# A change to a kernel

A Trainium2 kernel in Tile. Each change is traced through the code before it is run; then its result is given, and at the end why.

## The inputs

From the reference program:

~~~python
D_MODEL = 1024
BATCH = 1
SEQ = 512
DEPTH = 1
GRID_W = 64
CTX_LEN = 256
HG_HEADS = 4
HG_HEAD_DIM = 128
HG_WIDTH = HG_HEADS * HG_HEAD_DIM
DN_HEADS = 4
DN_HEAD_DIM = 128
DN_WIDTH = DN_HEADS * DN_HEAD_DIM
MIX_WIDTH = HG_WIDTH + DN_WIDTH
HG_CHUNK = 32
DN_CHUNK = 64
CONV_SIZE = 3
N_GROUPS = 4
EXPERTS_PER_GROUP = 4
N_EXPERTS = N_GROUPS * EXPERTS_PER_GROUP
TOP_K_IN_GROUP = 2
EXPERT_FF = 512
NORM_EPS = 1e-6
IN_SPLITS = [HG_WIDTH] * 5 + [DN_WIDTH] * 4 + [DN_HEADS] * 4
IN_COLS = sum(IN_SPLITS)
DEPTH_2 = 2
HEAD_DIM = 64
ROPE_THETA = 10000.0
Q_BLOCK = 128
EPS = 1e-6
N_MOD = 6
DIFF_HEADS = 4
DIFF_QK_DIM = HEAD_DIM
DIFF_V_DIM = 2 * HEAD_DIM
GQA_Q_HEADS = 8
GQA_KV_HEADS = 2
GQA_GROUP = GQA_Q_HEADS // GQA_KV_HEADS
ATTN_IN = DIFF_HEADS * (4 * DIFF_QK_DIM + DIFF_V_DIM) + (GQA_Q_HEADS + 2 * GQA_KV_HEADS) * HEAD_DIM
ATTN_OUT = DIFF_HEADS * DIFF_V_DIM + GQA_Q_HEADS * HEAD_DIM
SGU_DIM = D_MODEL
SGU_GROUPS = 4
SGU_CHUNK = 128
FFN_DIM = 2816
CONV_W = 3
def setup_inputs(seed=0):
    out = dict(first_inputs(seed))
    for name, value in second_inputs(seed + 1).items():
        if name != "x":
            out[name + "_2"] = value
    return out
def setup_inputs(seed=0):
    import zlib
    import numpy as np
    out = dict(_drawn_inputs(seed))
    spreads = {}
    factors = {'ctx': 3.984,
     'c_ctx': 6.634,
     'norm1_w': 7.722,
     'norm2_w': 6.238,
     'hg_norm_w': 8.0,
     'dn_norm_w': 8.0,
     'b_group': 8.0,
     'b_expert': 29.238,
     'final_norm_w': 2.741,
     'diff_lq1_2': 22.328,
     'diff_lq2_2': 3.477,
     'diff_lk2_2': 2.988,
     'diff_subln_2': 13.068,
     'gqa_q_norm_2': 8.0,
     'gqa_k_norm_2': 8.0,
     'sgu_b_s_2': 7.483,
     'ffn_conv_b_2': 19.026,
     'ffn_norm_2': 3.804,
     'diff_lk1_2': 8.0,
     'sgu_v_norm_2': 6.918}
    for name, (base, spread) in spreads.items():
        noise = np.random.default_rng([zlib.crc32(name.encode()), seed]).standard_normal(out[name].shape)
        drawn = base * np.exp(spread * noise) if base else spread * noise
        out[name] = jnp.asarray(drawn.astype(out[name].dtype))
    for name, factor in factors.items():
        out[name] = (out[name] * factor).astype(out[name].dtype)
    return out
~~~

## The kernel

This version passes the check below. Parts that the changes do not touch are left out, as marked.

~~~python
import math
from contextlib import ExitStack, contextmanager
from itertools import chain
import numpy as np
import concourse.bass as bass
import concourse.tile as tile
from concourse.bass import ds
from concourse import mybir
F32 = mybir.dt.float32
F32R = mybir.dt.float32r
BF16 = mybir.dt.bfloat16
I32 = mybir.dt.int32
# ... lines 13 to 16 left out
AX = mybir.AxisListType
PSUM = bass.MemoryType.PSUM
P = 128
D = 1024
KD = 8
T = 512
# ... lines 23 to 25 left out
def const_arrays():
    cst = {}
    cst["ident"] = np.eye(P, dtype=np.float32)
# ... lines 29 to 41 left out
    for k, v in cst.items():
        v = v.reshape(P, -1)
        names[k] = (off, v.shape[1])
        cols.append(v)
        off += v.shape[1]
    return names, np.ascontiguousarray(np.concatenate(cols, axis=1), dtype=np.float32)
CST_NAMES, CST = const_arrays()
def rope_tables():
    inv = (np.float32(10000.0) ** (-np.arange(16, dtype=np.float32) / np.float32(16))).astype(np.float32)
    tok = np.arange(T)
    ang = np.concatenate([(tok // 64)[:, None].astype(np.float32) * inv,
                          (tok % 64)[:, None].astype(np.float32) * inv], axis=1).astype(np.float32)
    cos, sin = np.cos(ang), np.sin(ang)
    toks = lambda a: a.reshape(4, P, -1).transpose(1, 0, 2)
    return np.concatenate([toks(a).reshape(P, -1) for a in (np.repeat(cos, 2, axis=1), sin, -sin)], axis=1)
# ... lines 57 to 75 left out
SB = np.ascontiguousarray(SM.sum(axis=1)[:, :7].reshape(P, -1))
SM = np.ascontiguousarray(SM[:, :, 2:7].reshape(P, -1))
VEC_ROWS = [
    ("c", 8), ("c_ctx", 8), ("c_2", 8), ("c_ctx_2", 8), ("norm1_w", 8), ("norm2_w", 8),
    ("final_norm_w", 8), ("mix_norm_2", 16), ("ffn_norm_2", 16), ("final_norm_2", 8),
    ("b_mod", 48), ("ada_b_2", 96), ("dn_conv_w", 108), ("ffn_conv_b_2", 88), ("ffn_conv_w_2", 264), ("sgu_b_s_2", 4),
# ... lines 82 to 88 left out
def vec_layout(inputs):
    return np.concatenate([np.asarray(inputs[n]).reshape(-1, P) for n, _ in VEC_ROWS]).T
def feature_major(a):
    return np.asarray(a)[0].T.reshape(KD, P, -1).transpose(1, 0, 2)
def router_layout(inputs):
# ... lines 94 to 97 left out
    b = np.concatenate([np.asarray(inputs[n]).reshape(1, -1) for n in ("b_group", "b_expert")], axis=1)
    return w.reshape(P, -1), b
def in_turn(parts, most, every, fill=None, newest=False):
    parts, active, turn, more = iter(parts), [], 0, True
    while active or more:
        if more and len(active) < most and turn % every == 0 or not active:
            part = next(parts, None)
            more = part is not None
            if more:
                active.append(part)
# ... lines 108 to 111 left out
        next(fill or iter(()), None)
    for _ in fill or ():
        pass
# ... lines 115 to 119 left out
def half_speed(steps):
    for _ in steps:
# ... lines 122 to 124 left out
class Kern:
    def __init__(self, ctx, tc, aps):
        self.tc, self.nc, self.aps = tc, tc.nc, aps
# ... lines 128 to 130 left out
        self.sp = pool("sp", 2)
        self.ps = pool("ps", 3, space=PSUM)
# ... lines 133 to 155 left out
    def pool(self, name, bufs=1, **k):
        return self.scope.enter_context(self.tc.tile_pool(name=name, bufs=bufs, side=self.side, **k))
# ... lines 158 to 164 left out
    def consts(self):
        nc = self.nc
        cst = self.cp.tile([P, CST.shape[1]], F32, name="cst")
        self.ident = cst[:, 0:P]
# ... lines 169 to 181 left out
    def router(self):
        nc = self.nc
        self.wr = self.cp.tile([P, KD, 32], F32, name="wr")
        nc.sync.dma_start(self.wr, self.aps["wr"].rearrange("p (k c) -> p k c", c=32))
# ... lines 186 to 193 left out
    def vectors(self):
        self.vflat = self.cp.tile([P, VEC_COLS], F32, name="vec")
        for cols in (slice(0, 32), slice(32, VEC_COLS)):
            self.nc.sync.dma_start(self.vflat[:, cols], self.aps["vec"][:, cols])
            yield
    def vec(self, name, a=0, b=None):
        o = VEC_OFF[name]
        rows = dict(VEC_ROWS)[name]
        return self.vflat[:, o + a:o + (rows if b is None else b)]
    def silu_cols(self, name, name2):
        nc = self.nc
        cc = self.cp.tile([P, KD, 32], F32, name="cc_" + name)
        nc.vector.memset(cc, 0.0)
        for j, nme in enumerate((name, name2)):
            if nme:
                nc.scalar.activation(cc[:, :, j], self.vec(nme), AF.Silu)
        return cc
    def matvec_steps(self, cc, w, bias, out, chunks, pool=None, bufs=2, mm=False):
        nc = self.nc
        todo = iter([(ch, half) for ch in chunks for half in range(2)])
        def load():
            ch, half = next(todo, (0, None))
            if half is None:
                return None
            raw = (pool or self.wp).tile([P, 2048], F32, name="wraw", bufs=bufs).rearrange("p (k c) -> p k c", c=512)
            self.loaded = nc.sync.dma_start(raw, w[half * 512:half * 512 + 512, ch * 512:ch * 512 + 512]
                                            .rearrange("(k p) c -> p k c", p=P))
            return raw
        raws = [load() for _ in range(bufs)]
        yield
        for ch in chunks:
            bank = lambda shape: self.mmp.tile(shape, F32, name="mm") if mm else \
                self.ps.tile(shape, F32, name="aux", tag="aux")
            pt = bank([P, 512])
            for half in range(2):
                raw = raws.pop(0)
                for k in range(4):
                    nc.tensor.matmul(pt[32 * k:32 * k + 32, :], cc[:, half * 4 + k, :], raw[:, k, :],
                                     start=half == 0, stop=half == 1, tile_position=(0, 32 * k))
                raws.append(load())
            ev = self.sp.tile([P, T], F32, name="sq", tag=f"sq{T}", bufs=3)
            nc.scalar.copy(ev, pt)
            yield
            tr = bank([P, 4, P])
            for s in range(4):
                nc.tensor.transpose(tr[:, s, :], ev[:, s * P:s * P + P], self.ident)
            red = self.sp.tile([P, 4, 2], F32, name="mred")
            nc.vector.tensor_reduce(red, tr.rearrange("p s (g r) -> p s r g", r=32)[:, :, 0:2, :],
                                    axis=AX.X, op=ALU.add)
            nc.vector.tensor_add(out[:, ch * 4:ch * 4 + 4, :], red,
                                 bias[:, ch * 4:ch * 4 + 4].unsqueeze(2).to_broadcast([P, 4, 2]))
# ... lines 245 to 252 stand in the diff
                                  .rearrange("(k p) c -> p k c", p=P))
                for k in range(nk):
                    c = cc[:, k0 + k, 0:1]
                    if k0 + k == 0:
# ... lines 257 to 269 stand in the diff
        accs = accs or []
        if k == 0:
            acc = pool.tile([P, t], F32, name="ssum", tag=f"ssum{t}", bufs=1)
            nc.scalar.activation(acc, src, AF.Square)
            return [acc]
        if k < few or ts.start in (None, 0):
            sq = pool.tile([P, t], F32, name="sq", tag=f"sq{t}", bufs=9 - few)
        if k < few:
            nc.scalar.activation(sq, src, AF.Square)
            nc.gpsimd.tensor_add(accs[0], accs[0], sq)
            return accs
        if ts.start in (None, 0):
            accs = accs + [sq]
        nc.scalar.activation(accs[k - few + 1][:, ts], src, AF.Square)
        return accs
    def msq(self, accs, j0, nt, eps=EPS):
        nc = self.nc
        m = len(accs)
        p = self.ps.tile([P, nt, m], F32, name="aux", tag="aux")
        for i, a in enumerate(accs):
            for j in range(nt):
                nc.tensor.matmul(p[:, j, i:i + 1], a[:, (j0 + j) * P:(j0 + j + 1) * P], self.ones[:, 0:1],
                                 start=True, stop=True)
        r = self.sp.tile([P, nt], F32, name="rrt", bufs=4)
        nc.vector.tensor_reduce(r, p, axis=AX.X, op=ALU.add)
        nc.vector.tensor_scalar(r, r, 1.0 / D, eps, op0=ALU.mult, op1=ALU.add)
        return r
    def pow_half(self, r):
        self.nc.gpsimd.tensor_tensor(r, r, self.mhalf[:, :r.shape[-1]], op=ALU.pow)
    def spread(self, r):
        nt = r.shape[1]
        b = self.ps.tile([P, nt, P], F32, name="aux", tag="aux")
        for j in range(nt):
            self.nc.tensor.transpose(b[:, j, :], r[:, j:j + 1].to_broadcast([P, P]), self.ident)
        return b.rearrange("p a b -> p (a b)")
    def rstd(self, accs, j0, nt):
# ... lines 306 to 310 left out
    def rstds_of_two(self, p):
        nc = self.nc
        rr = self.sp.tile([P, 2, 4], F32, name="rr2")
# ... lines 314 to 324 left out
    def norm_mod(self, h, src, bs, w, mod, jsh, jsc, r):
        nc = self.nc
        hi, lo = h
        a = self.sp.tile([P, KD], F32, name="nma")
        nc.vector.scalar_tensor_tensor(a, mod[:, jsc * 8:jsc * 8 + 8, r], 1.0, w, op0=ALU.add, op1=ALU.mult)
        with self.phase():
            tp = self.pool("nm", 4)
            for i, b in enumerate(bs):
                ts = slice(i * 256, i * 256 + 256)
                for k in range(KD):
                    tmp = tp.tile([P, 256], F32, name="nmt")
                    nc.vector.scalar_tensor_tensor(tmp, src[:, k, ts], a[:, k:k + 1], b, op0=ALU.mult, op1=ALU.mult)
                    sh = mod[:, jsh * 8 + k, r:r + 1]
                    nc.scalar.activation(hi[:, k, ts], tmp, AF.Identity, bias=sh)
                    nc.vector.scalar_tensor_tensor(lo[:, k, ts], tmp, sh, hi[:, k, ts].bitcast(F32),
# ... lines 340 to 362 left out
    def unit(self, w, k0, nk, cols):
# ... lines 364 to 367 left out
        for k in range(0, nk, step):
# ... lines 369 to 376 left out
            pieces.append((k, m, v(hi), v(lo)))
# ... lines 378 to 383 left out
    def residual(self, x, gate, ob, p, ts=slice(None)):
        self.added = self.nc.vector.scalar_tensor_tensor(x[:, ob, ts], p, gate[:, ob, 0:1], x[:, ob, ts], op0=ALU.mult, op1=ALU.add)
    def gemm_feat(self, w, k0, nk, cols, h, t, halves=False):
        hhi, hlo = h
        ncb = sum(c[1] for c in cols) // P
        ps = [self.mmp.tile([P, t], F32, name="mm") for _ in range(ncb)]
        pieces = self.unit(w, k0, nk, cols)
        for ts in (slice(0, t // 2), slice(t // 2, t)) if halves else (slice(0, t),):
            for kp, m, whi, wlo in pieces:
                for cb in range(ncb):
                    cs = slice(cb * P, cb * P + P)
                    for k in range(m):
                        self.mm3(ps[cb][:, ts], whi[:, k, cs], wlo[:, k, cs], hhi[:, kp + k, ts], hlo[:, kp + k, ts],
                                 kp + k == 0, kp + k == nk - 1)
        return ps
    def out_proj(self, w, ahis, alos, x, gate, last=True, lead=None):
        nk_all = len(ahis)
        acc, bs = None, []
        for oc in range(4):
            p = [self.mmp.tile([P, T], F32, name="mm") for _ in range(2)]
# ... lines 404 to 409 left out
            for ts in halves:
                for k0, m, whi, wlo in pieces:
                    for cb in range(2):
                        for k in range(m):
                            kk = k0 + k
                            self.mm3(p[cb][:, ts], whi[:, k, cb * P:cb * P + P], wlo[:, k, cb * P:cb * P + P],
                                     ahis[kk][:, ts], alos[kk][:, ts], kk == 0, kk == nk_all - 1)
                for cb in range(2):
                    ob = oc * 2 + cb
                    self.residual(x, gate, ob, p[cb][:, ts], ts)
                    if last:
                        acc = self.ssq_add(acc, x[:, ob, ts], ob, T, ts=ts)
                if len(halves) > 1:
                    bs.append(self.rstd(acc, ts.start // P, 2))
        return bs
    def proj_tok(self, w, c0, n, hs, halves=False):
        todo = []
        for h, nt, evac in hs:
            for j0 in range(0, nt, 2):
                todo.append((h, j0, evac, self.mmp.tile([P, 2, n], F32, name="mm")))
        pieces = self.unit(w, 0, KD, [(c0, n)])
        order = [(a, b) for a in todo for b in pieces] if halves else [(a, b) for b in pieces for a in todo]
        for ((hhi, hlo), j0, evac, p), (kp, m, whi, wlo) in order:
            for j in range(2):
                ts = slice((j0 + j) * P, (j0 + j + 1) * P)
                for k in range(m):
                    kk = kp + k
                    self.mm3(p[:, j, :], hhi[:, kk, ts], hlo[:, kk, ts], whi[:, k, :n], wlo[:, k, :n],
# ... lines 438 to 440 left out
    def proj_tok_steps(self, w, cols, h, nt, evac):
# ... lines 442 to 444 left out
        for j0 in range(0, nt, 2):
            p = self.mmp.tile([P, 2, n], F32, name="mm")
            for kp, m, whi, wlo in pieces:
                for j in range(2):
                    ts = slice((j0 + j) * P, (j0 + j + 1) * P)
                    for k in range(m):
                        kk = kp + k
                        self.mm3(p[:, j, :], hhi[:, kk, ts], hlo[:, kk, ts], whi[:, k, :], wlo[:, k, :],
# ... lines 453 to 459 left out
    def to_feature(self, blocks, nt, h, w, done=()):
# ... lines 461 to 463 left out
        for b, src in enumerate(blocks):
# ... lines 465 to 467 left out
            if b not in done:
                p = self.ps.tile([P, nt, P], F32, name="aux", tag="aux")
                for j in range(nt):
                    nc.tensor.transpose(p[:, j, :], src[:, j, :], self.ident)
# ... lines 472 to 474 left out
            his.append(hi)
            los.append(lo)
# ... lines 477 to 481 left out
    def tok_into(self, dst, h, w, c0, func=AF.Copy):
        nc = self.nc
        for half in range(2):
            def ev(j, ps):
                nc.scalar.activation(dst[:, j:j + 2, half * 256:half * 256 + 256], ps, func)
            self.proj_tok(w, c0 + half * 256, 256, [(h, dst.shape[1], ev)])
    def forget_into(self, pool, p, k, lf=None, hi=None, lo=None):
# ... lines 489 to 494 left out
        nc.scalar.activation(t, t, AF.Ln, bias=1.0)
# ... lines 496 to 501 left out
    def hg_first(self, cp, hc, h, w, t, s0):
        nc = self.nc
        v = cp.tile([P, 2, 512], F32, name="cv")
        for d in range(2):
# ... lines 506 to 508 left out
            for half in range(2):
                hs = slice(half * 256, half * 256 + 256)
                self.proj_tok(w, 1536 + 512 * d + half * 256, 256,
                              [(hc, 2, lambda j, ps: self.forget_into(cp, ps, k[:, :, hs], lf[:, :, hs]))])
                yield
            for j in range(2):
                p = self.ps.tile([P, 512], F32, name="aux", tag="aux")
# ... lines 516 to 522 left out
            for half in range(2 - 2 * d):
                def ev(dst):
                    def f(j, ps):
                        nc.scalar.copy(dst[:, j:j + 2, half * 256:half * 256 + 256], ps)
                    return f
                self.proj_tok(w, 512 + half * 256, 256, [(hc, 2, ev(v)), (h, 4, ev(t["v"]))])
                yield
            p = self.ps.tile([P, 4, P], F32, name="aux", tag="aux")
# ... lines 531 to 536 left out
    def hg_gates(self, pool, h, w, t, ox):
        nc = self.nc
        for half in range(2):
            def ev(cb, p):
                nc.scalar.activation(t["kq"][:, half * 2 + cb, 1, :], p, AF.Silu)
            self.proj_feat(w, half * 256, 2, [(h, T, ev)])
            yield
        for half in range(2):
            def evg(j, ps):
                nc.scalar.activation(ox[:, j:j + 2, half * 256:half * 256 + 256], ps, AF.Silu)
            self.proj_tok(w, 1024 + half * 256, 256, [(h, 4, evg)])
            yield
        self.gate_weight(pool, ox, "hg_norm_w")
    def hg_prep(self, pool, h, w, t, heads):
        nc = self.nc
        self.exp_ln()
        for hd in range(4):
# ... lines 554 to 559 left out
            for d in range(2):
                p = self.ps.tile([P, 4, P], F32, name="aux", tag="aux")
                for c in range(4):
                    nc.tensor.transpose(p[:, c, :], kd[:, c, d, :], self.ident)
                nc.scalar.copy(kq[:, 2 * d, :], p.rearrange("p a b -> p (a b)"))
            yield
            for d in range(2):
                p = self.ps.tile([P, 4, P], F32, name="aux", tag="aux")
# ... lines 568 to 575 left out
            p = self.ps.tile([P, 4], F32, name="aux", tag="aux")
# ... lines 577 to 601 left out
    def hg_core(self, ready, s0, ox, fill=None):
# ... lines 603 to 605 left out
        sp = self.pool("hgs", 1, space=PSUM)
# ... lines 607 to 612 left out
        def head(h):
            if h not in heads:
# ... lines 615 to 618 left out
                for c in range(4):
                    nc.scalar.mul(v["att"][:, c, :], self.ident, v["dg"][:, c:c + 1])
            return heads[h]
        def finish(h):
            v = head(h)
            sq = cp.tile([P, 4, 2, P], F32, name="hss", bufs=1)
            for i in range(4):
                for d in range(2):
                    s, c = s0[:, d, h, :], i if d == 0 else 3 - i
                    nc.scalar.copy(sq[:, c, d, :], s)
                    if i < 3:
                        p = self.ps.tile([P, P], F32, name="aux", tag="aux")
# ... lines 631 to 633 left out
            po = self.ps.tile([P, 4, P], F32, name="aux", tag="aux")
# ... lines 635 to 639 left out
        def unit(h, pair, l0):
# ... lines 641 to 666 left out
            psm = sp.tile([P, 2, 2, P], F32, name="hS")
# ... lines 668 to 677 left out
        in_turn((unit(h, pair, l0) for h in range(4) for pair in range(2) for l0 in (0, 2, 4, 6)), 4, 1, fill)
    def dn_ab(self, pool, ab, nt):
# ... lines 680 to 693 left out
        nc.scalar.activation(t, t, AF.Ln, bias=1.0)
# ... lines 695 to 700 left out
        p = self.ps.tile([P, 5, nt * 8], F32, name="aux", tag="aux")
# ... lines 702 to 715 left out
    def proj_ab(self, pool, w, h, t):
# ... lines 717 to 723 left out
        p = self.ps.tile([P, nt, P], F32, name="aux", tag="aux")
        for j in range(nt):
            nc.tensor.transpose(p[:, j, :], tmp[:, j * P:j * P + P], self.ident)
        nc.vector.tensor_copy(ab, p[:, :, P - 16:])
        return ab
    def conv_tok(self, pool, dst, y, blk, nt, norm, scale=1.0):
        nc = self.nc
        nc.scalar.activation(y, y, AF.Silu)
        p = self.ps.tile([P, nt, P], F32, name="aux", tag="aux")
        for j in range(nt):
            nc.tensor.transpose(p[:, j, :], y[:, j * P:j * P + P], self.ident)
# ... lines 735 to 740 left out
        nc.vector.tensor_reduce(ss, sq, axis=AX.X, op=ALU.add)
# ... lines 742 to 745 left out
    def dn_conv(self, pool, w, h, t, which, dst, lat):
        nc = self.nc
        for half in range(2):
            def ev(cb, p):
                b = which * 4 + half * 2 + cb
                tap = lambda i, j: self.vec("dn_conv_w", (i * 3 + j) * 12 + b, (i * 3 + j) * 12 + b + 1)
                y = pool.tile([P, t], F32, name="cvy", bufs=3)
                nc.scalar.activation(y, p, AF.Identity, scale=tap(1, 1), bias=0.0)
# ... lines 754 to 770 left out
                hd = half * 2 + cb
                self.conv_tok(pool, dst[:, :, hd * P:hd * P + P], y, b, t // P, which < 2,
                              P ** -0.5 if which == 0 else 1.0)
            self.proj_feat(w, 2560 + which * 512 + half * 256, 2, [(h, t, ev)])
            yield
    def back_feature(self, dst, src, nt):
        nc = self.nc
        for h in range(4):
            p = self.ps.tile([P, nt, P], F32, name="aux", tag="aux")
            for j in range(nt):
                nc.tensor.transpose(p[:, j, :], src[:, j, h * P:h * P + P], self.ident)
# ... lines 782 to 784 left out
    def dn_chunk(self, pool, d, c, x, ab, s, po, finish=None, zero=False, last=False):
# ... lines 786 to 793 left out
        aux = lambda: self.ps.tile(full, F32, name="aux", tag="aux")
# ... lines 795 to 798 left out
        def tr4(p, src):
            for h in range(4):
                nc.tensor.transpose(p[:, h, :], src[:, h, :], self.ident)
# ... lines 802 to 807 left out
        p = aux()
# ... lines 809 to 829 left out
        p = aux()
# ... lines 831 to 841 left out
        after_a = nc.gpsimd.tensor_sub(a, a, self.ident.unsqueeze(1).to_broadcast(full))
        for l in range(5, -1, -1):
            yield
            p = aux()
# ... lines 846 to 875 left out
        if po is not None:
            nc.gpsimd.tensor_mul(e, e, x["qk", c][d])
            p = aux()
# ... lines 879 to 921 left out
    def dn_consts(self, pool):
        nc = self.nc
        self.identb = pool.tile([P, P], BF16, name="identb")
        nc.vector.tensor_copy(self.identb, self.ident)
        self.ident16 = pool.tile([P, P], F16, name="ident16")
        nc.vector.tensor_copy(self.ident16, self.ident)
# ... lines 928 to 951 left out
    def dn_proj(self, st, h, w, ox, spilled):
# ... lines 953 to 955 left out
        with self.phase():
# ... lines 957 to 959 left out
            for i, n in ((1, "k"), (0, "q"), (2, "v")):
                for _ in self.dn_conv(tp, w, h, T, i, x[n], True):
# ... lines 962 to 968 left out
    def dn_core(self, op, xc, x, ab, s0, ox, fill=None):
# ... lines 970 to 980 left out
        for i in range(4):
            for d in range(2):
                c = i if d == 0 else 3 - i
                chunks.append(self.dn_chunk(cp, d, c, x, ab, s0[:, d], o[:, c], None if i < 2 else
                                            lambda c=c: finish(c), False, i == 3))
        chunks[NG] = first(chunks[NG])
        in_turn(iter(chunks), 5, 3, fill)
    def first_max(self, pool, v, n, name):
        nc = self.nc
        m = pool.tile([P, 4], F32, name=name + "m")
        nc.vector.tensor_reduce(m, v, axis=AX.X, op=ALU.max)
# ... lines 992 to 995 left out
        nc.vector.tensor_reduce(rm, r, axis=AX.X, op=ALU.max)
# ... lines 997 to 999 left out
    def slot_onehot(self, pool, posm, name, bufs=2):
# ... lines 1001 to 1007 left out
    def gather_slots(self, pool, oh, hh, name):
# ... lines 1009 to 1011 left out
        for k in range(KD):
            if k % 2 == 0:
                x.append(pool.tile([P, 2, 2, n, P], F32R, name=name + "xg", bufs=4))
            p = self.ps.tile([P, 2, n * P], F32, name="aux", tag="aux")
# ... lines 1016 to 1022 left out
    def hidden(self, pool, x, i, wg, wu, bufs=2):
        nc = self.nc
        pp = []
        for w in (wg, wu):
# ... lines 1027 to 1035 left out
            pp.append(p)
# ... lines 1037 to 1041 left out
    def turned(self, pool, a, bufs=2):
        nc = self.nc
        p = self.ps.tile([P, 4, P], F32, name="aux", tag="aux")
        for k in range(4):
            nc.tensor.transpose(p[:, k, :], a[:, k * P:k * P + P], self.ident)
# ... lines 1047 to 1050 left out
    def down(self, pool, a, wd, ysd, slot, bufs=2):
        nc = self.nc
        ahi, alo = a
        py = [self.mmp.tile([P, 512], F32, name="mm") for _ in range(2)]
# ... lines 1055 to 1063 left out
        nc.gpsimd.indirect_dma_start(out=ysd, out_offset=bass.IndirectOffsetOnAxis(ap=slot[0], axis=0), in_=y,
                                     in_offset=None, compute_op=ALU.add)
    def slot_rows(self, pool, oh, tw, name):
        nc = self.nc
        n = oh.shape[2]
        p = self.ps.tile([P, n * P], F32, name="aux", tag="aux")
        for j in range(4):
            nc.tensor.matmul(p[:3 * n, :], tw[:, j].rearrange("p e c -> p (e c)"), oh[:, j].rearrange("p n s -> p (n s)"),
                             start=j == 0, stop=j == 3)
        s = pool.tile([P, n * P], F32, name=name + "rs")
        nc.vector.tensor_copy(s[:3 * n, :], p[:3 * n, :])
        p = self.ps.tile([P, n, 3 * n], F32, name="aux", tag="aux")
        for i in range(n):
            nc.tensor.transpose(p[:, i, :], s[:3 * n, i * P:i * P + P], self.ident[:3 * n, :3 * n])
        out = []
        for i in range(n):
            v = p[:, i, 3 * i:3 * i + 3]
            w = pool.tile([P, 2], F32, name=name + "rw", bufs=4)
            nc.vector.tensor_scalar(w[:, 1:2], v[:, 0:1], 0.0, self.c["part"], op0=ALU.is_equal, op1=ALU.mult)
            row = pool.tile([P, 1], I32, name=name + "ri", bufs=4)
            nc.vector.scalar_tensor_tensor(row, v[:, 0:1], float(T), w[:, 1:2], op0=ALU.add, op1=ALU.add)
            nc.vector.tensor_reduce(w[:, 0:1], v[:, 1:3], axis=AX.X, op=ALU.add)
            out.append((row, w[:, 0:1]))
        return out
    def moe(self, dp, hhi, late, ysd, x, bs, mod, fill):
        nc, tc = self.nc, self.tc
        self.side = "right"
        rp = self.pool("route", 1)
        mvstack = ExitStack()
        fill = fill(mvstack.enter_context(tc.tile_pool(name="mv", bufs=1)))
        next(fill)
        lg = rp.tile([P, 4, 32], F32, name="lg")
        hh = [hhi, rp.tile([P, 4, D], F32R, name="htlo")]
        with self.phase():
            hp = self.pool("moeh", 1)
            a = self.sp.tile([P, KD], F32, name="nma")
            nc.vector.scalar_tensor_tensor(a, mod[:, 32:40, 0], 1.0, self.vec("norm2_w"), op0=ALU.add, op1=ALU.mult)
# ... lines 1101 to 1113 stand in the diff
                        nc.tensor.transpose(p[:, j, k % 2, :], h[:, j * P:j * P + P], self.ident)
# ... lines 1115 to 1120 stand in the diff
            for j in range(4):
                nc.tensor.transpose(p[:, j, :], ev[:, j * P:j * P + P], self.ident)
            nc.vector.tensor_reduce(lg, p.rearrange("p j (g c) -> p j c g", c=32), axis=AX.X, op=ALU.add)
            nc.vector.tensor_add(lg[:, :, 0:20], lg[:, :, 0:20], self.br.unsqueeze(1).to_broadcast([P, 4, 20]))
        for _ in fill:
            pass
        mvstack.close()
        gl = lg[:, :, 0:4]
        el = lg[:, :, 4:20].rearrange("p j (g e) -> p j g e", e=4)
        s4, s44 = [P, 4, 4], [P, 4, 4, 4]
        gm, goh = self.first_max(rp, gl, 4, "g")
        ge = rp.tile(s4, F32, name="ge")
        nc.vector.tensor_sub(ge, gl, gm.unsqueeze(2).to_broadcast(s4))
        nc.scalar.activation(ge, ge, AF.Exp)
        gw = rp.tile([P, 4], F32, name="gw")
        nc.vector.tensor_reduce(gw, ge, axis=AX.X, op=ALU.add)
        nc.vector.reciprocal(gw, gw)
        t44 = rp.tile(s44, F32, name="t44")
        nc.vector.tensor_mul(t44, el, goh.unsqueeze(3).to_broadcast(s44))
        eg = rp.tile(s4, F32, name="eg")
        nc.vector.tensor_reduce(eg, t44.rearrange("p j g e -> p j e g"), axis=AX.X, op=ALU.add)
        m1, o1 = self.first_max(rp, eg, 4, "e1")
        nc.vector.scalar_tensor_tensor(eg, o1, -3e38, eg, op0=ALU.mult, op1=ALU.add)
        m2, o2 = self.first_max(rp, eg, 4, "e2")
        wt = rp.tile([P, 2, 4], F32, name="wt")
        nc.vector.tensor_sub(m2, m2, m1)
        nc.scalar.activation(m2, m2, AF.Exp)
        nc.vector.tensor_scalar(m1, m2, 1.0, None, op0=ALU.add)
        nc.vector.reciprocal(m1, m1)
        nc.vector.tensor_mul(wt[:, 0, :], m1, gw)
        nc.vector.tensor_mul(wt[:, 1, :], wt[:, 0, :], m2)
        e12 = rp.tile([P, 2, 4, 16], F32, name="e12")
        for c, o in enumerate((o1, o2)):
            nc.vector.tensor_mul(e12[:, c].rearrange("p j (g e) -> p j g e", e=4),
                                 goh.unsqueeze(3).to_broadcast(s44), o.unsqueeze(2).to_broadcast(s44))
        mm = rp.tile([P, 4, 16], F32, name="mmask")
        nc.vector.tensor_add(mm, e12[:, 0], e12[:, 1])
        p = self.ps.tile([P, 2, 64], F32, name="aux", tag="aux")
# ... lines 1159 to 1181 left out
        nc.vector.tensor_reduce(nov, fl, axis=AX.XY, op=ALU.add)
# ... lines 1183 to 1194 left out
        with self.phase():
# ... lines 1196 to 1203 left out
            *_, a = self.hidden(ep, xg, 0, w("w_gate", 0), w("w_up", 0))
            for e in range(16):
# ... lines 1206 to 1216 left out
                if steps:
                    *_, a = steps
# ... lines 1219 to 1222 left out
    def moe_add(self, pool, sums, ysd, x, gate, w):
# ... lines 1224 to 1231 left out
        for k in range(KD):
            p = self.ps.tile([P, 4, P], F32, name="aux", tag="aux")
            for j in range(4):
                nc.tensor.transpose(p[:, j, :], ys[:, j, k * P:k * P + P], self.ident)
# ... lines 1236 to 1240 left out
    def moe_overflow(self, dp, hh, ysd, tw, posm, ovl):
# ... lines 1242 to 1245 left out
        with tc.If(nov > 0), self.phase():
# ... lines 1247 to 1254 left out
            with tc.For_i(0, nov) as i, self.phase():
# ... lines 1256 to 1267 left out
                *_, a = self.hidden(lp, x, 0, w("w_gate"), w("w_up"), 1)
# ... lines 1269 to 1283 left out
    def head_rms(self, pool, x, nt, nh, w):
        nc = self.nc
        for j in range(nt):
# ... lines 1287 to 1289 left out
            nc.vector.tensor_reduce(ss, sq, axis=AX.X, op=ALU.add)
# ... lines 1291 to 1293 left out
    def stack(self, pool, src, nt, both, name, bufs=4):
# ... lines 1295 to 1301 left out
        for b in range(1 + both):
            o = pool.tile([P, nt * P], F32R, name=f"{name}{b}", bufs=bufs)
            for j0 in range(0, nt, 4):
                n = min(4, nt - j0)
                p = self.ps.tile([P, n, P], F32, name="aux", tag="aux")
                for j in range(n):
                    nc.tensor.transpose(p[:, j, :], st[:, j0 + j, b:b + 2, :].bitcast(F32), self.ident)
                (nc.vector.tensor_copy if b else nc.scalar.copy)(o[:, j0 * P:(j0 + n) * P],
                                                                p.rearrange("p a b -> p (a b)"))
            outs.append(o)
# ... lines 1312 to 1320 left out
    def softmax_exp(self, pool, s, ssum):
        nc = self.nc
        m = pool.tile([P, 1], F32, name="smax", bufs=6)
        nc.vector.tensor_reduce(m, s[:, :768], axis=AX.X, op=ALU.max, negate=True)
        p = pool.tile([P, 768], F32, name="pexp", bufs=6)
        nc.scalar.activation(p, s[:, :768], AF.Exp, bias=m, accum_out=ssum)
        return p
    def transpose_p(self, pool, p):
        nc = self.nc
        pt = pool.tile([P, 6, P], F32, name="pT", bufs=4)
        for a, n in ((0, 3), (3, 3)):
            tp = self.ps.tile([P, n, P], F32, name="aux", tag="aux")
            for j in range(n):
                nc.tensor.transpose(tp[:, j, :], p[:, (a + j) * P:(a + j + 1) * P], self.ident)
# ... lines 1335 to 1381 left out
    def attention_core(self, t):
# ... lines 1383 to 1395 left out
        nc.vector.tensor_reduce(ls, lp, axis=AX.X, op=ALU.add)
# ... lines 1397 to 1416 left out
        def unit(n, qt):
# ... lines 1418 to 1446 left out
            for k in range(6):
                for j, pt in enumerate(pts):
                    nc.tensor.matmul(av[j * 64:j * 64 + 64, qt, :], hd["v"][:, k, :], pt[:, k, :],
                                     start=k == 0, stop=k == 5, tile_position=(0, j * 64))
# ... lines 1451 to 1453 left out
    def gqa_out(self, pool, o, av, sm):
        nc = self.nc
        nc.vector.reciprocal(sm, sm)
        p = self.ps.tile([P, 4, P], F32, name="aux", tag="aux")
        for j in range(4):
            for i in range(2):
                nc.tensor.matmul(p[i * 64:i * 64 + 64, j, :], sm[:, j, i:i + 1].to_broadcast([P, 64]), self.ident,
                                 start=True, stop=True, tile_position=(0, i * 64))
        nc.scalar.copy(o, p)
        nc.vector.tensor_mul(o, o, av)
    def diff_out(self, pool, o, i, av, sm, sub):
# ... lines 1465 to 1474 left out
        nc.vector.tensor_reduce(ss, sq, axis=AX.X, op=ALU.add)
# ... lines 1476 to 1482 left out
    def sgu(self, x, h, hz, gate):
# ... lines 1484 to 1491 left out
        p = self.ps.tile([P, 4, P], F32, name="aux", tag="aux")
        for g in range(4):
            nc.tensor.transpose(p[:, g, :], ws[:, g, :], self.ident)
# ... lines 1495 to 1506 left out
        for j in range(nt):
            v = z[:, j, D:]
            nc.vector.scalar_tensor_tensor(v, v, rs[:, j:j + 1], vn, op0=ALU.mult, op1=ALU.mult)
            for half in range(2):
                p = self.ps.tile([P, 2, 256], F32, name="aux", tag="aux")
                for g in range(2):
                    gg = half * 2 + g
                    nc.tensor.matmul(p[:, g, :], wst[:, gg, :], z[:, j, D + gg * 256:D + gg * 256 + 256],
                                     start=True, stop=True)
                for g in range(2):
                    gg = half * 2 + g
                    u = z[:, j, gg * 256:gg * 256 + 256]
                    nc.vector.scalar_tensor_tensor(u, p[:, g, :], self.vec("sgu_b_s_2", gg, gg + 1), u,
# ... lines 1520 to 1523 left out
    def conv_ffn(self, l, x, h, gate, fill=iter(())):
# ... lines 1525 to 1528 left out
        acc = None
        for half in range(2):
            ahis, alos = [], []
            nblk = 11
            f0 = half * nblk
            f = f0
            while f < f0 + nblk:
                nb = min(2, f0 + nblk - f)
                sil = []
                units = [[(f * P, nb * P)], [(FFN + f * P, nb * P)]] if nb == 2 else \
                    [[(f * P, P), (FFN + f * P, P)]]
                for ui, cols in enumerate(units):
                    pair = self.gemm_feat(wu, 0, KD, cols, h, T, f + ui == 0)
                    for cb in range(2):
                        isg = (ui == 0) if nb == 2 else (cb == 0)
                        fb = f + (cb if nb == 2 else 0)
                        p = pair[cb]
                        gb = fb + (0 if isg else 22)
                        cw = [self.vec("ffn_conv_w_2", l * 132 + tap * 44 + gb, l * 132 + tap * 44 + gb + 1)
                              for tap in range(3)]
                        cb_ = self.vec("ffn_conv_b_2", l * 44 + gb, l * 44 + gb + 1)
                        y = fp.tile([P, T], F32, name="cy", bufs=4)
                        nc.scalar.activation(y, p, AF.Identity, scale=cw[1], bias=cb_)
                        nc.vector.scalar_tensor_tensor(y[:, 1:], p[:, :T - 1], cw[0], y[:, 1:],
                                                       op0=ALU.mult, op1=ALU.add)
                        nc.vector.scalar_tensor_tensor(y[:, :T - 1], p[:, 1:], cw[2], y[:, :T - 1],
                                                       op0=ALU.mult, op1=ALU.add)
                        if isg:
                            sg = fp.tile([P, T], F32, name="csg", bufs=3)
                            nc.scalar.activation(sg, y, AF.Silu)
                            sil.append(sg)
                        else:
                            sg = sil[cb if nb == 2 else 0]
                            nc.gpsimd.tensor_mul(y, y, sg)
                            ahi = fp.tile([P, T], F32R, name="ahi", bufs=12)
                            alo = fp.tile([P, T], F32R, name="alo", bufs=12)
                            self.split(ahi, alo, y)
                            ahis.append(ahi)
                            alos.append(alo)
                f += nb
                for _ in range(1 + (f < 8)):
                    next(fill, None)
            bs = self.out_proj(wd[f0 * P:(f0 + nblk) * P], ahis, alos, x, gate, half == 1)
        return bs
    def load_x(self, pool, src, t, name):
        x = name if pool is self.sp else pool.tile([P, KD, t], F32, name=name)
        acc = None
        for k in range(0, KD, 2):
            self.nc.sync.dma_start(x[:, k:k + 2, :], src[:, k:k + 2, :])
            for i in range(2):
                acc = self.ssq_add(acc, x[:, k + i, :], k + i, t, pool)
        return x, acc
    def final_out(self, x, bs, w, out):
        nc = self.nc
        for i, b in enumerate(bs):
            ts = slice(i * 256, i * 256 + 256)
            for k in range(KD):
                nc.scalar.mul(x[:, k, ts], x[:, k, ts], w[:, k:k + 1])
            for k, n in ((0, 2), (2, 2), (4, 2), (6, 2)):
                xk = x[:, k:k + n, ts]
                with ExitStack() as after:
                    if i == 0 and k >= 4:
                        after.enter_context(self.tc.issue_after(self.added.ins))
                    nc.vector.tensor_mul(xk, xk, b.unsqueeze(1).to_broadcast([P, n, 256]))
                nc.sync.dma_start(out[:, k:k + n, ts], xk)
def build(tc, aps):
    nc = tc.nc
    with ExitStack() as ctx:
        K = Kern(ctx, tc, aps)
        vectors = K.vectors()
        consts = K.consts()
        next(vectors)
        next(consts)
        cc = K.silu_cols("c", "c_ctx")
        cc2 = K.silu_cols("c_2", "c_ctx_2")
        mod, mod0, mod1 = (K.cp.tile([P, 48, 2], F32, name=f"mod{n}") for n in range(3))
        ada0 = lambda f, chunks, *a: f(cc2, aps["ada_w_2"][0], K.vec("ada_b_2", 0, 48), mod0, chunks, *a)
        w = aps["w_in"][0]
        n1 = K.vec("norm1_w")
        sd = ctx.enter_context(tc.tile_pool(name="spill", bufs=1, space=bass.MemoryType.DRAM))
        dnd = {n: sd.tile([P, a, b], F32, name="dn" + n) for n, a, b in (("k", 2, 512), ("v", 2, 512), ("kT", 4, TC))}
        hcd = [sd.tile([P, KD, TC], F32, name="hcd" + n) for n in ("hi", "lo")]
        ysd = sd.tile([T + P, D], F32, name="ysd")
        mn = K.vec("mix_norm_2", 0, 8)
        with K.phase():
            mp = K.pool("mix")
            oxh = mp.tile([P, 4, 512], F32, name="oxh")
            with ExitStack() as hstack:
                h = K.new_h(hstack.enter_context(tc.tile_pool(name="h", bufs=1, side="right")))
                with K.phase():
                    hgp = K.pool("hgp")
                    hs0 = hgp.tile([P, 2, 4, P], F32, name="hs0")
                    t = {"v": hgp.tile([P, 4, 512], F32, name="hgv"), "kq": hgp.tile([P, 4, 3, T], F32, name="hgkq")}
                    with K.phase(4, 3):
                        hc = K.new_h(K.pool("hpc"), TC)
                        K.side = "right"
                        with K.phase():
                            xp = K.pool("xp")
                            with K.phase():
                                wm = K.matvec_steps(cc, aps["w_mod"][0], K.vec("b_mod"), mod, range(4), K.pool("mv"), 4)
                                next(wm)
                                xc, accc = K.load_x(xp, aps["ctx"], TC, "xcT")
                                next(consts)
                                next(vectors)
                                for _ in range(4):
                                    next(wm)
                                r = K.msq(accc, 0, 2)
                                K.pow_half(r)
                                for _ in wm:
                                    pass
                            K.norm_mod(hc, xc, [K.spread(r)], n1, mod, 0, 1, 1)
                        with K.phase():
                            K.side = None
                            K.split_on = [(None, None)]
                            first = K.hg_first(K.pool("hgc"), hc, h, w, t, hs0)
                            K.side = "right"
                            with tc.issue_after(K.loaded.ins):
                                next(first)
                                next(first)
                                x, acc = K.load_x(K.sp, aps["x"], T, t["kq"].rearrange("p h c t -> p (h c) t")[:, 0:KD, :])
                            K.norm_mod(h, x, K.rstds(acc, T), n1, mod, 0, 1, 0)
                            with tc.issue_after(K.loaded.ins):
# ... lines 1651 to 1657 stand in the diff
                                pass
                        K.split_on = [(None, None), (None, nc.gpsimd)]
                        with K.phase():
                            wm = K.matvec_on_dve(K.pool("mv"), cc, aps["w_mod"][0], K.vec("b_mod"), mod, range(7, 12))
                            tp = K.pool("dct")
                            lat = K.hg_gates(tp, h, w, t, oxh)
                            for _ in K.dn_ctx(mp, tp, hc, w, dnd):
                                next(lat, None)
                                next(wm, None)
                            for _ in chain(lat, wm):
                                pass
                    K.split_on = [(None, None)]
                    with K.phase(2, 2, 0):
                        heads = {}
                        prep = K.hg_prep(K.pool("hgt"), h, w, t, heads)
                        def ready(i):
                            while i not in heads:
                                next(prep)
                            return heads[i]
                        ready(0)
                        K.hg_core(ready, hs0, oxh, half_speed(prep))
                op = K.pool("mix2")
                oxd = op.tile([P, 4, 512], F32, name="oxd")
                dstack = ExitStack()
                st = dstack.enter_context(tc.tile_pool(name="dst", bufs=1))
                ds0 = st.tile([P, 2, 4, P], F32, name="ds0")
                K.dn_consts(st)
                with K.phase(4):
                    xc, x, ab = K.dn_proj(st, h, w, oxd, dnd)
                    K.split_on = [(None, None)]
            with K.phase(5, 0):
                K.dn_core(op, xc, x, ab, ds0, oxd, ada0(K.matvec_steps, (0, 1, 2, 3, 4, 6, 7, 8, 9)))
            dstack.close()
            xp = ctx.enter_context(tc.tile_pool(name="xp", bufs=1, side="right"))
            x = K.reload(xp.tile([P, KD, T], F32, name="xT"), aps["x"])
            with K.phase(4):
# ... lines 1694 to 1704 left out
                bs = K.out_proj(aps["w_out"][0], his, los, x, mod[:, 16:24, :], lead=lead)
# ... lines 1706 to 1713 left out
        with K.phase():
            K.wlp = K.pool("wl", 4)
            with K.phase(5, 0, 4):
                K.moe(sd, hhi, reload_hc, ysd, x, bs, mod, lambda pool: ada0(K.matvec_steps, range(5, 6), pool, 2, True))
            qp, st = right(qstack, "qst"), right(astack, "astore")
            with K.phase(4, 0, 1):
                hl = K.pool("hp")
                K.side = "right"
                with K.phase():
                    fn = K.vec("final_norm_w")
                    sums = K.pool("sums", space=PSUM).tile([P, 4, 2], F32, name="sums")
                    with K.phase():
                        K.moe_add(K.pool("ysp"), sums, ysd, x, mod[:, 40:48, :], fn)
                    K.side = None
                    bx, bs = K.rstds_of_two(sums)
                    wn = K.sp.tile([P, KD], F32, name="wn")
# ... lines 1730 to 1737 left out
        with K.phase(4):
# ... lines 1739 to 1744 left out
            for l, mod in enumerate((mod0, mod1)):
                if l == 1:
                    h = K.norm_mod(K.new_h(hp), x, bs, K.vec("mix_norm_2", 8, 16), mod, 0, 1, 0)
                    with K.phase():
                        bs = K.sgu(x, h, K.new_h(K.pool("hz")), mod[:, 16:24, :])
                h = K.norm_mod(K.new_h(hp), x, bs, K.vec("ffn_norm_2", 8 * l, 8 * l + 8), mod, 3, 4, 0)
                with K.phase():
                    mv = K.pool("mv")
                    fill = chain(*(K.matvec_on_dve(mv, cc2, aps["ada_w_2"][i], K.vec("ada_b_2", 48 * i, 48 * i + 48), m, chs, 2, 4)
                                   for i, m, chs in ((0, mod0, range(10, 12)), (1, mod1, range(12)))))
                    K.split_on = [(None, None), (None, None if l else nc.gpsimd)]
                    bs = K.conv_ffn(l, x, h, mod[:, 40:48, :], iter(()) if l else fill)
                    K.split_on = [(None, None)]
            K.final_out(x, bs, K.vec("final_norm_2"), aps["out"])
_INS = ["w_mod", "w_in", "w_out", "hg_norm_w", "dn_a_log", "dn_dt_bias", "dn_norm_w", "w_gate", "w_up", "w_down", "ada_w_2", "attn_w_in_2", "attn_w_out_2", "diff_lq1_2",
        "diff_lk1_2", "diff_lq2_2", "diff_lk2_2", "diff_subln_2", "gqa_q_norm_2", "gqa_k_norm_2", "sgu_w_in_2",
        "sgu_v_norm_2", "sgu_w_s_2", "sgu_w_out_2", "ffn_w_up_2", "ffn_w_down_2"]
def arrays_of(inputs):
    a = {n: inputs[n] for n in _INS}
    a["vec"] = vec_layout(inputs)
    a["wr"], a["br"] = router_layout(inputs)
# ... lines 1766 to 1768 left out
def kernel(**inputs):
# ... lines 1770 to 1772 left out
    arrays, aps = {}, {}
    for name, a in arrays_of(inputs).items():
        arrays[f"in_{name}_dram"] = a
        aps[name] = nc.dram_tensor(f"in_{name}_dram", a.shape, mybir.dt.from_np(a.dtype), kind="ExternalInput").ap()
    aps["out"] = nc.dram_tensor("out_0_dram", (P, KD, T), F32, kind="ExternalOutput").ap()
# ... lines 1778 to 1781 left out
~~~

## The check

Each version is built for the chip and then run in the instruction-level simulator with its race detector on. The run must end, and the outputs must be finite and agree with the reference within bounds. A version can fail by a data race, a semaphore race, a deadlock, NaN or inf, wrong values, a read of memory that it has not written, or a refusal by the build. The simulator fills memory that was never written with NaN and refuses most reads of bytes that still belong to an earlier tile. Tile gives a tile its slot at its first write; tiles of one tag take their slots in the order in which the code first writes them, while other ready work may be reordered; a deadlock over slots is found when the kernel is built. The race detector takes semaphore waits and drains, with what follows from them, as order. Queue order serves between TensorE's matmuls and transposes, except in the row-tile case below; on another engine it does not order a compute instruction's write after an earlier compute instruction's read, whatever the distance. It also counts as data races, when nothing orders them, two engines on one PSUM bank and 32-partition quadrant, reads included; two matmuls from different row tiles of one tiling mode into one bank and quadrant; and two Pool instructions in which different Q7 cores both read or both write the same 16 partitions, the cores being counted from each operand's start partition. A wait on an engine's compute instruction covers its earlier compute instructions. Most reads of SBUF or PSUM bytes last written under another tensor's name are refused, padding included.

## Change 1, to the kernel above

~~~diff
--- before.py
+++ after.py
@@ -245,8 +245,19 @@
             yield
     def matvec_on_dve(self, pool, cc, w, bias, out, chunks, nk=2, bufs=3):
         nc = self.nc
+        def total(ch, acc):
+            p = self.ps.tile([P, 4, P], F32, name="aux", tag="aux")
+            for s in range(4):
+                nc.tensor.transpose(p[:, s, :], acc[:, s * P:s * P + P], self.ident)
+            red = self.sp.tile([P, 4, 2], F32, name="mred")[:, :, 0]
+            nc.vector.tensor_reduce(red, p, axis=AX.X, op=ALU.add)
+            nc.vector.tensor_add(out[:, ch * 4:ch * 4 + 4, 0], red, bias[:, ch * 4:ch * 4 + 4])
+        before = None
         for ch in chunks:
-            acc = pool.tile([P, 512], F32, name="mva")
+            if before:
+                total(*before)
+            acc = pool.tile([P, 512], F32, name="mva", bufs=2)
+            before = ch, acc
             for k0 in range(0, KD, nk):
                 raw = pool.tile([P, nk, 512], F32, name="mvr", bufs=bufs)
                 nc.sync.dma_start(raw, w[k0 * P:(k0 + nk) * P, ch * 512:ch * 512 + 512]
@@ -257,13 +268,9 @@
                         nc.vector.tensor_scalar(acc, raw[:, k, :], c, None, op0=ALU.mult)
                     else:
                         nc.vector.scalar_tensor_tensor(acc, raw[:, k, :], c, acc, op0=ALU.mult, op1=ALU.add)
-            p = self.ps.tile([P, 4, P], F32, name="aux", tag="aux")
-            for s in range(4):
-                nc.tensor.transpose(p[:, s, :], acc[:, s * P:s * P + P], self.ident)
-            red = self.sp.tile([P, 4, 2], F32, name="mred")[:, :, 0]
-            nc.vector.tensor_reduce(red, p, axis=AX.X, op=ALU.add)
-            nc.vector.tensor_add(out[:, ch * 4:ch * 4 + 4, 0], red, bias[:, ch * 4:ch * 4 + 4])
-            yield
+            yield
+        total(*before)
+        yield
     def ssq_add(self, accs, src, k, t, pool=None, ts=slice(None), few=6):
         nc = self.nc
         pool = pool or self.sp
@@ -1101,13 +1108,12 @@
             plg = self.mmp.tile([P, T], F32, name="mm")
             for i, b in enumerate(bs):
                 j0, ts = 2 * i, slice(i * 256, i * 256 + 256)
+                four = []
                 for k in range(KD):
                     h = hp.tile([P, 256], F32, name="moeh", bufs=8)
+                    four.append(h)
                     nc.vector.scalar_tensor_tensor(h, x[:, k, ts], a[:, k:k + 1], b, op0=ALU.mult, op1=ALU.mult)
                     nc.scalar.activation(h, h, AF.Identity, bias=mod[:, 24 + k, 0:1])
-                    g = k % 4
-                    nc.tensor.matmul(plg[32 * g:32 * g + 32, ts], self.wr[:, k, :], h, start=k < 4, stop=k >= 4,
-                                     tile_position=(0, 32 * g))
                     if k % 2 == 0:
                         p = self.mmp.tile([P, 2, 2, P], F32, name="mm")
                     for j in range(2):
@@ -1115,6 +1121,10 @@
                     if k % 2:
                         at = lambda t: t[:, j0:j0 + 2, (k - 1) * P:(k + 1) * P]
                         self.split(at(hh[0]), at(hh[1]), p.rearrange("p j k e -> p j (k e)"))
+                    if k % 4 == 3:
+                        for g in range(4):
+                            nc.tensor.matmul(plg[32 * g:32 * g + 32, ts], self.wr[:, k - 3 + g, :], four[k - 3 + g],
+                                             start=k < 4, stop=k >= 4, tile_position=(0, 32 * g))
             ev = self.sp.tile([P, T], F32, name="sq", tag=f"sq{T}", bufs=3)
             nc.scalar.copy(ev, plg)
             p = self.ps.tile([P, 4, P], F32, name="aux", tag="aux")
@@ -1651,7 +1661,7 @@
                                 K.router()
                                 next(first)
                             K.side = None
-                            wm = K.matvec_on_dve(K.pool("mv"), cc, aps["w_mod"][0], K.vec("b_mod"), mod, range(4, 7))
+                            wm = K.matvec_on_dve(K.pool("mv"), cc, aps["w_mod"][0], K.vec("b_mod"), mod, range(4, 7), 1, 5)
                             for _ in first:
                                 next(wm, None)
                             for _ in wm:
~~~

### Trace

1. The hunks, in order.
 - `matvec_on_dve`, first half: the reduction of a chunk becomes the closure `total(ch, acc)`, called at the top of the next trip. Tag `mva` gets `bufs=2`. It touches `aux` PSUM tiles, `mred`, and `out[:, ch*4:ch*4+4, 0]`.
 - `matvec_on_dve`, second half: the inline reduction goes. One `yield` stays per chunk, then come `total(*before)` and one more `yield`.
 - `moe`, first half: `four` collects the `moeh` tiles, and the per-`k` router matmul goes.
 - `moe`, second half: at `k % 4 == 3`, four router matmuls go into `plg`.
 - `build`: the call for chunks 4 to 6 now passes `nk=1, bufs=5`.

2. The closure, run by hand over `range(4, 7)`. Trip 4: `before` is None, so acc4 is filled, `before = (4, acc4)`, yield. Trip 5: `total(4, acc4)` writes `out[:, 16:20, 0]`, then acc5 is filled. Trip 6: `total(5, acc5)`, then acc6. After the loop: `total(6, acc6)` writes columns 24:28. With two `mva` slots, acc6 takes acc4's slot. The transposes that read acc4 are issued in trip 5, before acc6's first write, so the release does not wait on anything later. No cycle arises here. The transposes take SBUF in and PSUM out, `red` has the same shape as before, and the `tensor_reduce` has one PSUM input. All operands stay legal.

3. Does `nk=1` break the load? `raw` is `[P, 1, 512]`, and the source rows `k0*128:(k0+1)*128` split by `(k p)` with p=128 give k=1. The inner loop has only k=0, and `c = cc[:, k0, 0:1]`. The test `k0 + k == 0` still picks the overwriting form once per chunk. Space for this pool: before, 3·4096 + 2048 = 14336 bytes per partition; after, 5·2048 + 2·2048 = 14336. It is unchanged. The pools of the other two uses grow by 2048 bytes each.

4. The new count of yields: n chunks now give n+1 yields, and the last `total` runs only on the (n+1)-th `next`. Who supplies those?
 - Chunks 4 to 6: `for _ in first: next(wm, None)` and then `for _ in wm:` with its `pass`. Drained to the end.
 - Chunks 7 to 11: `for _ in chain(lat, wm): pass`. Drained to the end.
 - The `ada_w_2` fill: `chain` over `range(10, 12)` into `mod0` and `range(12)` into `mod1`, handed to `conv_ffn` for `l == 0`. This one is consumed only by `next(fill, None)` in the printed loop, and nothing after the call drains it. Are there enough calls?

5. The calls in `conv_ffn`, after `f += nb`, number `1 + (f < 8)`. Half 0 starts at f=0: f becomes 2, 4, 6, 8, 10, 11, giving 2+2+2+1+1+1 = 9. Half 1 starts at f=11: f becomes 13, 15, 17, 19, 21, 22, giving six. The sum is 15.
 Before the change the chain had 2 + 12 = 14 yields, and all work was done by the 14th, so 15 calls sufficed.
 After it the chain has 3 + 13 = 16 yields. Calls 1 to 3: chunk 10 filled; total(10) and chunk 11 filled; total(11) of `mod0`. Call 4 exhausts the first generator and fills chunk 0 of the second. Call 5 does total(0) and fills chunk 1. Call 15 does total(10) and fills chunk 11, then stops at the `yield`. `total(11, acc)` for `mod1` needs call 16, which the loop does not make.

6. Could the four left-out lines at the head of `conv_ffn` advance `fill`? They must bind at least `nc`, `fp`, `wu` and `wd`, all used below and not bound in the printed part. That fills four lines if one name is bound per line; the content is unseen. For `l == 1` the fill is `iter(())`, so nothing there continues the generator, and the `fill` name is used nowhere else. On the printed lines the last total is never emitted.

7. Who reads the missing columns? `total(11)` would write `out[:, 44:48, 0]` of `mod1`. For `l == 1` the gate is `mod[:, 40:48, :]`, and `residual` reads `gate[:, ob, 0:1]`. ob 4 to 7 are columns 44 to 47, element 0. `out_proj` runs oc 0 to 3 with ob = 2·oc + cb, so ob 4 is reached at oc=2. Does any other line write these bytes? `mod1` is one of the three `K.cp.tile([P, 48, 2], ...)` tiles, with no memset printed, and chunks 0 to 10 cover only columns 0 to 43. So they are unwritten.

8. What does that read see? `mod1` is a tile of the constants pool, allocated at the start of `build`. Nothing printed shows those bytes serving an earlier tile, so the refusal for another tile's data does not clearly apply. Memory never written is filled with NaN, so `scalar_tensor_tensor(x, p, gate, x, mult, add)` puts NaN into x[:, 4:8]. From there it passes into `ssq_add`, the rstd and `final_out`. The other layer is safe: `mod0` columns 40:48 are complete by call 3, and half 0's `out_proj` comes after 9 calls.

9. The `moe` matmuls. At k=3 the four use h0 to h3 with `start=True` into quadrants g=0 to 3; at k=7 they use h4 to h7 with `start=False, stop=True`. Index `k - 3 + g` and `wr[:, k-3+g]` agree with the old `g = k % 4`. Each start clears one bank × quadrant, and the column tiles are in different quadrants. Per the Trainium skill's PSUM page, groups in different quadrants of one bank are independent. For i=1 the starts come after the i=0 groups ended, and cleared bits leave data in columns 0:256 intact. These are column tiles in one row group, so the row-tile conflict does not arise.

10. Slots there: `moeh` has 8. The first tile of i=1 takes h0's slot, whose last readers (transposes at k=0 and the matmul at k=3) are already issued. In tag `mm`, `plg` is now first written after the two `p` tiles of k=0 and k=2. Those are released by splits at k=1 and k=3, both issued before the matmuls. No wait points forward, so this suspicion closes.

11. Weighing. The router regrouping, the two-slot `mva` and `nk=1` all hold. The lost last step of the fill is fixed in the instruction stream, whatever the schedule: 15 calls against 16 needed. The forecast is that the build goes through and the last layer's gate reads never-written bytes of `mod1`, so NaN turns up in x and the output. Lesser possibilities are that the same read is reported as an unwritten read, or that the 2 KiB growth meets a limit.

Verdict before the run: it produces NaN or inf (chance of passing: 5 in 100).

### Result

The version read memory that it had not written, or went out of bounds.

~~~text
RuntimeError: Attempt to read data for sbuf tensor mod2_81 (id: 12) accessed memory that's uninitialized
~~~

## Trying a fix

Step 5 found this fault: 15 calls meet 16 yields. The `mod2` in `mod2_81` is `mod1`, named by `f"mod{n}"` at n=2. Its columns 44 to 47 stay unwritten, as step 7 says. The closing `yield` after `total(*before)` is superfluous and adds one per generator.

~~~diff
--- before.py
+++ after.py
@@ -271,5 +271,4 @@
             yield
         total(*before)
-        yield
     def ssq_add(self, accs, src, k, t, pool=None, ts=slice(None), few=6):
         nc = self.nc
~~~

The chain has 2 + 12 = 14 yields again. Call 3 does the last total of `mod0` and fills chunk 0 of `mod1`; call 15 resumes after the last yield, runs `total(11, acc)` and ends, before half 1's `out_proj`. The other two uses are drained by loops. No tile or byte is added. The remaining risk is a fault in the rest of the change that the stopped run had not yet reported. Chance of passing: 90 in 100.

The patched version passed the check.

The pass confirms that 15 calls now suffice and that the build, race detector and values accept the rest of the change; the router hunk was not tested alone, and the patched version was not run on a chip. The patch cures the fault and keeps the deferred reductions, but no surplus call is left. Raising the bound in `1 + (f < 8)` to 10 would instead supply a sixteenth call.

## Why change 1 failed

The check decides the case: a version can fail by a read of memory that it has not written. Before the change, the fill's reduction stood ahead of its `yield`, and call 14 of the 15 wrote these columns, with one call to spare. A chip would be harmed: by the code, the gates of layer 1 for `ob` 4 to 7 would be whatever bytes stood in SBUF (not run).

The trace in hindsight. The cause was reached, but the predicted symptom was not the reported one: the forecast was NaN, and the run ended in a refused read of uninitialized memory. Step 5 decided it; its 15 calls against 16 recount correctly.

Step 8 is false in "puts NaN into x[:, 4:8]": the simulator refused the read first. Step 11 repeats this with "so NaN turns up in x and the output", and ranks the true outcome, "reported as an unwritten read", among lesser possibilities.

Step 6 rested on left-out lines; the failing run bears out that nothing there supplied the missing call. Step 11's doubt that "the 2 KiB growth meets a limit" is settled: the patched version keeps that growth and passes.

To carry over. When a change moves a generator's last work behind a `yield`, recount the consumer's `next` calls wherever nothing drains the generator, and find who reads the outputs of the final step.
